# Startup reordering: PE warm-up matmuls, a finer first-chunk schedule, ordered constant loads, two more staging slots, raised evacuation priority and retuned lags

A Trainium2 kernel in Tile, reviewed for correctness before it was run.

## The reference

~~~python
import math
import jax, jax.numpy as jnp
from jax import lax
import numpy as np
D_MODEL = 2048
BATCH = 1
SEQ = 512
DEPTH = 2
GRID_W = 64
CTX_LEN = 256
D_POOL = D_MODEL // 2
D_ATTN = D_MODEL // 2
D_MIX = D_POOL + D_ATTN
POOL_WINDOWS = (2, 4, 8, 16)
N_POOL_GROUPS = len(POOL_WINDOWS)
POOL_GROUP = D_POOL // N_POOL_GROUPS
DIFF_HEAD_DIM = 64
N_DIFF_HEADS = D_ATTN // (2 * DIFF_HEAD_DIM)
V_HEAD_DIM = 2 * DIFF_HEAD_DIM
ROPE_PAIRS = DIFF_HEAD_DIM // 4
ROPE_BASE = 10000.0
Q_BLOCK = 128
EPS = 1e-6
O_POOL_V = 0
O_POOL_G = O_POOL_V + D_POOL
O_Q = O_POOL_G + D_POOL
O_K = O_Q + D_ATTN
O_V = O_K + D_ATTN
O_ATTN_G = O_V + D_ATTN
D_IN = O_ATTN_G + D_ATTN
kernel_name = 'hybrid_pool_diffattn_prefix_block'
def rms_norm(x, w):
    xf = x.astype(jnp.float32)
    y = xf * lax.rsqrt(jnp.mean(xf * xf, axis=-1, keepdims=True) + EPS)
    return (y * w.astype(jnp.float32)).astype(x.dtype)
def adaln_params(cond, w_ada, b_ada):
    mod = jax.nn.silu(cond) @ w_ada + b_ada
    shift, scale, gate = jnp.split(mod, 3, axis=-1)
    return shift[:, None, :], scale[:, None, :], gate[:, None, :]
def multiscale_pool(v, pool_w, pool_scale):
    B, L, _ = v.shape
    vf = v.astype(jnp.float32)
    csum = jnp.concatenate([jnp.zeros((B, 1, D_POOL), jnp.float32), jnp.cumsum(vf, axis=1)], axis=1)
    t = jnp.arange(L)
    outs = []
    for g, w in enumerate(POOL_WINDOWS):
        sl = slice(g * POOL_GROUP, (g + 1) * POOL_GROUP)
        lo = jnp.clip(t - w // 2, 0, L)
        hi = jnp.clip(t + w // 2, 0, L)
        cs = csum[:, :, sl]
        cnt = (hi - lo).astype(jnp.float32)[None, :, None]
        mean = (jnp.take(cs, hi, axis=1) - jnp.take(cs, lo, axis=1)) / cnt
        outs.append(mean - vf[:, :, sl])
    pooled = jnp.stack(outs, axis=2)
    mixed = jnp.einsum('blgc,gcd->blgd', pooled, pool_w.astype(jnp.float32))
    return (mixed.reshape(B, L, D_POOL) * pool_scale.astype(jnp.float32)).astype(v.dtype)
def axial_rope_tables(L, dtype):
    rows = L // GRID_W
    row = jnp.broadcast_to(jnp.arange(rows)[:, None], (rows, GRID_W)).reshape(-1).astype(jnp.float32)
    col = jnp.broadcast_to(jnp.arange(GRID_W)[None, :], (rows, GRID_W)).reshape(-1).astype(jnp.float32)
    inv_freq = ROPE_BASE ** (-jnp.arange(ROPE_PAIRS, dtype=jnp.float32) / ROPE_PAIRS)
    ang_r = row[:, None] * inv_freq
    ang_c = col[:, None] * inv_freq
    shape = (1, L, 1, 1, ROPE_PAIRS)
    cos_r = jnp.cos(ang_r).reshape(shape).astype(dtype)
    sin_r = jnp.sin(ang_r).reshape(shape).astype(dtype)
    cos_c = jnp.cos(ang_c).reshape(shape).astype(dtype)
    sin_c = jnp.sin(ang_c).reshape(shape).astype(dtype)
    return (cos_r, sin_r, cos_c, sin_c)
def rotate_half(x, cos, sin):
    x1, x2 = jnp.split(x, 2, axis=-1)
    return jnp.concatenate([x1 * cos - x2 * sin, x2 * cos + x1 * sin], axis=-1)
def apply_axial_rope(x, tables):
    cos_r, sin_r, cos_c, sin_c = tables
    half = DIFF_HEAD_DIM // 2
    return jnp.concatenate([rotate_half(x[..., :half], cos_r, sin_r),
                            rotate_half(x[..., half:], cos_c, sin_c)], axis=-1)
def diff_attend(q, k, v, lam):
    s = jnp.einsum('bqhnd,bkhnd->bhnqk', q, k).astype(jnp.float32) * (DIFF_HEAD_DIM ** -0.5)
    p = jax.nn.softmax(s, axis=-1)
    a = p[:, :, 0] - lam * p[:, :, 1]
    return jnp.einsum('bhqk,bkhe->bqhe', a.astype(v.dtype), v)
def merge_branches(p, o_attn, lam_init, pool_w, pool_scale, subln_w, w_out):
    B, L = p.shape[:2]
    pool_o = multiscale_pool(p[..., O_POOL_V:O_POOL_G], pool_w, pool_scale) * jax.nn.silu(p[..., O_POOL_G:O_Q])
    attn_o = (rms_norm(o_attn, subln_w).reshape(B, L, D_ATTN) * (1.0 - lam_init)
              * jax.nn.silu(p[..., O_ATTN_G:D_IN]))
    return jnp.concatenate([pool_o, attn_o], axis=-1) @ w_out
def hybrid_layer(x, ctx, c, c_ctx, rope_tables, layer_idx, update_ctx,
                 norm_w, w_ada, b_ada, w_in, pool_w, pool_scale, q_norm_w, k_norm_w,
                 lambda_q1, lambda_k1, lambda_q2, lambda_k2, subln_w, w_out):
    B, L, _ = x.shape
    C = ctx.shape[1]
    f32 = jnp.float32
    lam_init = 0.8 - 0.6 * math.exp(-0.3 * layer_idx)
    lam = (jnp.exp(jnp.sum(lambda_q1.astype(f32) * lambda_k1.astype(f32)))
           - jnp.exp(jnp.sum(lambda_q2.astype(f32) * lambda_k2.astype(f32))) + lam_init)
    shift, scale, gate = adaln_params(c, w_ada, b_ada)
    shift_c, scale_c, gate_c = adaln_params(c_ctx[None, :], w_ada, b_ada)
    h = rms_norm(x, norm_w) * (1 + scale) + shift
    hc = rms_norm(ctx, norm_w) * (1 + scale_c) + shift_c
    ctx_cols = slice(0, D_IN) if update_ctx else slice(O_K, O_ATTN_G)
    base = ctx_cols.start
    pc = hc @ w_in[:, ctx_cols]
    kc = rms_norm(pc[..., O_K - base:O_V - base].reshape(B, C, N_DIFF_HEADS, 2, DIFF_HEAD_DIM), k_norm_w)
    vc = pc[..., O_V - base:O_ATTN_G - base].reshape(B, C, N_DIFF_HEADS, V_HEAD_DIM)
    p = h @ w_in
    q = apply_axial_rope(rms_norm(p[..., O_Q:O_K].reshape(B, L, N_DIFF_HEADS, 2, DIFF_HEAD_DIM), q_norm_w), rope_tables)
    k = apply_axial_rope(rms_norm(p[..., O_K:O_V].reshape(B, L, N_DIFF_HEADS, 2, DIFF_HEAD_DIM), k_norm_w), rope_tables)
    v = p[..., O_V:O_ATTN_G].reshape(B, L, N_DIFF_HEADS, V_HEAD_DIM)
    k_all = jnp.concatenate([kc, k], axis=1)
    v_all = jnp.concatenate([vc, v], axis=1)
    nb = L // Q_BLOCK
    qb = q.reshape(B, nb, Q_BLOCK, N_DIFF_HEADS, 2, DIFF_HEAD_DIM).swapaxes(0, 1)
    o = lax.map(lambda qi: diff_attend(qi, k_all, v_all, lam), qb)
    o = o.swapaxes(0, 1).reshape(B, L, N_DIFF_HEADS, V_HEAD_DIM)
    x_new = x + gate * merge_branches(p, o, lam_init, pool_w, pool_scale, subln_w, w_out)
    if update_ctx:
        qc = rms_norm(pc[..., O_Q:O_K].reshape(B, C, N_DIFF_HEADS, 2, DIFF_HEAD_DIM), q_norm_w)
        oc = diff_attend(qc, kc, vc, lam)
        ctx_new = ctx + gate_c * merge_branches(pc, oc, lam_init, pool_w, pool_scale, subln_w, w_out)
    else:
        ctx_new = ctx
    return x_new, ctx_new
def setup_inputs(seed: int = 0) -> dict:
    key = jax.random.key(seed)
    ks = jax.random.split(key, 18)
    f32 = jnp.float32
    def nrm(k, shape, s):
        return jax.random.normal(k, shape, f32) * s
    def gain(k, shape):
        return 1.0 + 0.02 * jax.random.normal(k, shape, f32)
    return {
        'x': nrm(ks[0], (BATCH, SEQ, D_MODEL), 1.0),
        'c': nrm(ks[1], (BATCH, D_MODEL), 1.0),
        'ctx': nrm(ks[2], (BATCH, CTX_LEN, D_MODEL), 1.0),
        'c_ctx': nrm(ks[3], (D_MODEL,), 1.0),
        'norm_w': gain(ks[4], (DEPTH, D_MODEL)),
        'w_ada': nrm(ks[5], (DEPTH, D_MODEL, 3 * D_MODEL), D_MODEL ** -0.5),
        'b_ada': nrm(ks[6], (DEPTH, 3 * D_MODEL), 0.02),
        'w_in': nrm(ks[7], (DEPTH, D_MODEL, D_IN), D_MODEL ** -0.5),
        'pool_w': nrm(ks[8], (DEPTH, N_POOL_GROUPS, POOL_GROUP, POOL_GROUP), POOL_GROUP ** -0.5),
        'pool_scale': gain(ks[9], (DEPTH, D_POOL)),
        'q_norm_w': gain(ks[10], (DEPTH, DIFF_HEAD_DIM)),
        'k_norm_w': gain(ks[11], (DEPTH, DIFF_HEAD_DIM)),
        'lambda_q1': nrm(ks[12], (DEPTH, DIFF_HEAD_DIM), 0.1),
        'lambda_k1': nrm(ks[13], (DEPTH, DIFF_HEAD_DIM), 0.1),
        'lambda_q2': nrm(ks[14], (DEPTH, DIFF_HEAD_DIM), 0.1),
        'lambda_k2': nrm(ks[15], (DEPTH, DIFF_HEAD_DIM), 0.1),
        'subln_w': gain(ks[16], (DEPTH, V_HEAD_DIM)),
        'w_out': nrm(ks[17], (DEPTH, D_MIX, D_MODEL), D_MIX ** -0.5),
    }
def reference(x, c, ctx, c_ctx, norm_w, w_ada, b_ada, w_in, pool_w, pool_scale,
              q_norm_w, k_norm_w, lambda_q1, lambda_k1, lambda_q2, lambda_k2, subln_w, w_out):
    rope_tables = axial_rope_tables(x.shape[1], x.dtype)
    for l in range(DEPTH):
        x, ctx = hybrid_layer(x, ctx, c, c_ctx, rope_tables, l, l < DEPTH - 1,
                              norm_w[l], w_ada[l], b_ada[l], w_in[l], pool_w[l], pool_scale[l],
                              q_norm_w[l], k_norm_w[l], lambda_q1[l], lambda_k1[l],
                              lambda_q2[l], lambda_k2[l], subln_w[l], w_out[l])
    return x
_drawn_inputs = setup_inputs
def setup_inputs(seed=0):
    import zlib
    import numpy as np
    out = dict(_drawn_inputs(seed))
    spreads = {}
    factors = {'norm_w': 3.982,
     'pool_scale': 6.084,
     'q_norm_w': 8.0,
     'k_norm_w': 8.0,
     'lambda_q1': 3.452,
     'lambda_k1': 2.679,
     'lambda_q2': 3.085,
     'lambda_k2': 4.008,
     'subln_w': 40.231}
    for name, (base, spread) in spreads.items():
        noise = np.random.default_rng([zlib.crc32(name.encode()), seed]).standard_normal(out[name].shape)
        drawn = base * np.exp(spread * noise) if base else spread * noise
        out[name] = __import__('jax').numpy.asarray(drawn.astype(out[name].dtype))
    for name, factor in factors.items():
        out[name] = (out[name] * factor).astype(out[name].dtype)
    return out
~~~

## The kernel before

This version passed the check below.

Parts that the change does not touch are left out, as marked.

~~~python
import math
from contextlib import ExitStack
import concourse.bass as bass
from concourse import mybir
from concourse.masks import make_identity
from concourse._compat import with_exitstack
F32 = mybir.dt.float32
F32R = mybir.dt.float32r
AF = mybir.ActivationFunctionType
ALU = mybir.AluOpType
AX = mybir.AxisListType
PSUM = bass.MemoryType.PSUM
DRAM = bass.MemoryType.DRAM
P = 128
DEPTH = 2
D = 2048
SEQ = 512
CTX = 256
TOK = SEQ + CTX
KC = D // P
NH = 8
HD = 64
GRID_W = 64
EPS = 1e-6
WINDOWS = (2, 4, 8, 16)
XT = SEQ // P
AT = TOK // P
NB = D // 512
PADW = 8
CTX0 = PADW + SEQ + PADW
VPW = CTX0 + CTX + PADW
U_PV, U_PG, U_Q, U_K, U_V, U_AG = 0, 8, 16, 24, 32, 40
@with_exitstack
def tile_hybrid_block(ctx: ExitStack, tc, xt, cc, w_in, w_out, w_sc00, w_sc0, w_sh0, w_mod0, w_mod1, b_col, norm_col,
                      pool_w, pool_scale, qk_w, subln, lams, cos_t, sin_t, edge_t, out):
    nc = tc.nc
    const = ctx.enter_context(tc.tile_pool(name="const", bufs=1))
    hpool = ctx.enter_context(tc.tile_pool(name="hpool", bufs=1))
    wpool = ctx.enter_context(tc.tile_pool(name="wpool", bufs=1))
    dram = ctx.enter_context(tc.tile_pool(name="dram", bufs=1, space=DRAM))
    pmisc = ctx.enter_context(tc.tile_pool(name="pmisc", bufs=2, space=PSUM))
    mring = [0.0, 0.0]
    def misc(name, hold=None):
        mring.pop(0)
        mring.append(clk[0] + (BH if hold is None else hold))
        return pmisc.tile([P, 512], F32, tag="m", name=name)
# ... lines 47 to 49 left out
    def ordered(ins, cost):
        i = ins.ins
        if chain[0] is not None:
            tc.add_manual_dep(i, chain[0].name,
# ... lines 54 to 57 left out
    def behind(ins):
        if chain[0] is not None and PIN:
            tc.add_manual_dep(ins.ins, chain[0].name,
# ... lines 61 to 63 left out
    def queued(ins):
        if last_load[0] is not None:
            tc.add_manual_dep(ins.ins, last_load[0].name,
                              mybir.DependencyInfo(mybir.DependencyClass.NoSync, mybir.DependencyReason.DATA),
                              reason="load order")
        last_load[0] = ins.ins
    def mm(out, a, b, start, stop):
        n = out.free_size()
        if a.dtype == F32R:
# ... lines 73 to 80 left out
    def mm3(out, ah, al, bh, bl, start, stop):
        mm(out, ah, bh, start, False)
        mm(out, ah, bl, False, False)
        mm(out, al, bh, False, stop)
    def transposes(pt, srcs, w=P):
        for j, a in enumerate(srcs):
            ordered(nc.tensor.transpose(pt[:, j * w:(j + 1) * w], a, ident[:a.shape[0], :a.shape[0]]), 0.109)
    def add_side(gen, lag=0.0, bg=False):
        sides.append([gen, clk[0] + lag, bg, True, False])
    def step(s):
        s[4] = True
        try:
            v = next(s[0])
# ... lines 94 to 96 left out
    def tick():
        for s in list(sides):
            if s in sides and not s[4] and s[1] <= clk[0] and (not s[3] or mring[0] <= clk[0]):
                step(s)
    def hurry(bg=False):
        step(min((s for s in sides if (bg or not s[2]) and not s[4]), key=lambda s: s[1]))
    def until(done, bg=False):
        while not done():
            hurry(bg)
    def drain(bg=True):
        while bg and sides:
            step(min(sides, key=lambda s: s[1]))
        while any(not s[2] for s in sides):
            hurry()
    ident = const.tile([P, P], F32, name="ident")
    make_identity(nc, ident)
    ones = const.tile([P, 1], F32, name="ones")
    nc.vector.memset(ones, 1.0)
    csil = const.tile([P, KC, 2], F32, name="csil")
    nc.sync.dma_start(csil, cc)
    ctmp = const.tile([P, KC, 2], F32, tag="ctmp", name="ctmp")
    nc.scalar.activation(ctmp, csil, AF.Exp, scale=-1.0)
# ... lines 119 to 121 left out
    csil32 = wpool.tile([P, KC, 32], F32, tag="ac0", name="csil32")
    nc.gpsimd.memset(csil32, 0.0)
    nc.vector.tensor_scalar(csil32[:, :, :2], csil, 1.0, None, ALU.mult)
    fold = const.tile([P, 2], F32, name="fold")
# ... lines 126 to 128 left out
    def columns(pt, row, n):
        for i in range(n):
            mm(pt[:, 2 * i:2 * i + 2], row[:, i * P:(i + 1) * P], fold, True, True)
    bcol = const.tile([P, DEPTH, KC, 3], F32, name="bcol")
    ncol = const.tile([P, DEPTH, KC], F32, name="ncol")
    edge = const.tile([P, 4, 2, 8], F32, name="edge")
    pscol = const.tile([P, DEPTH, 8], F32, name="pscol")
    slcol = const.tile([P, DEPTH], F32, name="slcol")
    def late_consts():
        nc.sync.dma_start(edge, edge_t.partition_broadcast(P))
        nc.sync.dma_start(pscol, pool_scale)
        nc.sync.dma_start(slcol, subln)
        nc.vector.tensor_scalar(pscol, pscol, 0.5, None, ALU.mult)
        for l in range(DEPTH):
            li = 0.8 - 0.6 * math.exp(-0.3 * l)
            nc.vector.tensor_scalar(slcol[:, l:l + 1], slcol[:, l:l + 1], 0.5 * (1.0 - li), None, ALU.mult)
    csil_d = dram.tile([KC, 2, P], F32, name="csil_d")
    merged_d = dram.tile([DEPTH, KC, P, TOK], F32, name="merged_d")
    attn_d = dram.tile([DEPTH, NH, P, TOK], F32, name="attn_d")
    x1_d = dram.tile([KC, P, SEQ], F32, name="x1_d")
    gcol = [const.tile([P, KC, 2], F32, name=f"gcol{l}") for l in range(DEPTH)]
    known = set()
    hh = [q[:, j] for i in range(KC // 4) for q in [hpool.tile([P, 4, TOK + 2], F32R, tag=f"hh{i}", name=f"hh{i}")]
# ... lines 152 to 157 left out
    def raw_tile(src, n, nm):
        if raws[2:]:
            pool, tag, bufs = raws[2][raws[0] % len(raws[2])]
            raws[0] += 1
            r = pool.tile([P, 512], F32, tag=tag, name=f"wr_{nm}", bufs=bufs)
            queued(nc.sync.dma_start(r[:, :n], src))
            return r[:, :n]
        raws[0] = (raws[0] + 1) % raws[1]
        if raws[0] == 2:
            r = wpool.tile([P, TOK], F32, tag="wx", name=f"wr_{nm}")
        else:
            r = wpool.tile([P, 512], F32, tag="wr", name=f"wr_{nm}", bufs=2)
        nc.sync.dma_start(r[:, :n], src)
        return r[:, :n]
    def load_split(src, nm, pool=None, tags=None):
        r = raw_tile(src, 512, nm)
        if pool:
            h, lo = (pool.tile([P, TOK], F32R, tag=t, name=f"{t}_{nm}")[:, :512] for t in tags)
        else:
            h = wpool.tile([P, 512], F32R, tag="wh", name=f"wh_{nm}", bufs=6)
            lo = wpool.tile([P, 512], F32R, tag="wl", name=f"wl_{nm}", bufs=6)
# ... lines 179 to 182 left out
    modcol = [None, const.tile([P, KC, 2, 2], F32, name="modcol")]
    acol = [const.tile([P, KC, 2], F32, name=f"acol{l}") for l in range(DEPTH)]
    def spread_csil():
        pt = misc("csilT")
        ordered(nc.tensor.transpose(pt[:2 * KC, :P], csil.rearrange("p k c -> p (k c)"), ident), 0.109)
        row = wpool.tile([P, 512], F32, tag="wp", name="csilR")[:2 * KC, :P]
        nc.vector.tensor_scalar(row, pt[:2 * KC, :P], 1.0, None, ALU.mult)
        nc.sync.dma_start(csil_d.rearrange("k c p -> (k c) p"), row)
    def wide_tile(nm):
        return wpool.tile([P, 512], F32, tag="wp", name=nm)
    def mod_sums(nm, srcs, conds, tot, close):
        n = len(srcs)
        part = const.tile([P, 2 * KC, 2], F32, tag="part", name=f"part_{nm}")
        tiles = {}
        def load(i):
            if i < 4 * n:
                w = wpool.tile([P, 512], F32, tag="wa", name=f"sw{nm}_{i}", bufs=2)
# ... lines 200 to 203 left out
        for s in range(4):
            ct = {}
            for c in conds:
                ct[c] = wpool.tile([P, 512], F32, tag=f"ac{c}", name=f"ct{c}_{nm}_{s}")
# ... lines 208 to 232 left out
    def shift_stream(pscore, ap, pace):
        shcol = const.tile([P, KC, 2], F32, tag="ctmp", name="shcol")
# ... lines 235 to 237 left out
        def load():
            i = len(tiles)
            if i < total:
                pool, tag, bufs = ring[i % len(ring)]
                w = pool.tile([P, 2, 256], F32, tag=tag, name=f"wsh{i}", bufs=bufs)
# ... lines 243 to 247 left out
        acc = pscore.tile([P, 4, 512], F32, tag="sc", name="shacc")
        for b in range(4):
# ... lines 250 to 257 left out
            row = wpool.tile([P, 512], F32, tag="wp", name=f"shr{b}")
            nc.scalar.activation(row, acc[:, b], AF.Copy)
            yield pace
            pt = misc(f"sht{b}")
            columns(pt, row, 4)
            k = 4 * b
            nc.vector.tensor_tensor(shcol[:, k:k + 4], pt[:, :8].rearrange("p (k c) -> p k c", c=2),
                                    bcol[:, 0, k:k + 4, 0].unsqueeze(2).to_broadcast([P, 4, 2]), ALU.add)
            for j in range(k, k + 4):
                split(shcol[:, j, :], hh[j][:, TOK:], hl[j][:, TOK:])
            yield -0.1
        tables[0] = layer_tables(0)
    def scale_shift():
        m = modcol[1].rearrange("p k i c -> p (k i) c")
        def close(j):
            k = j // 2
            v = modcol[1][:, k:k + 2]
            nc.vector.tensor_tensor(v, v, bcol[:, 1, k:k + 2, :2].unsqueeze(3).to_broadcast([P, 2, 2, 2]), ALU.add)
            nc.vector.scalar_tensor_tensor(acol[1][:, k:k + 2], v[:, :, 1, :], 1.0,
                                           ncol[:, 1, k:k + 2].unsqueeze(2).to_broadcast([P, 2, 2]), ALU.add, ALU.mult)
        yield from mod_sums("ss", [w_mod1[j % 2, j // 2] for j in range(2 * KC)], (0, 1), m, close)
        known.add("mod1")
    def gate_columns(l, conds):
        src = w_mod1[2] if l else w_mod0
        cs = slice(conds[0], conds[-1] + 1)
        yield from mod_sums(f"g{l}", [src[j] for j in range(KC)], conds, gcol[l], lambda j: None)
        nc.vector.tensor_tensor(gcol[l][:, :, cs], gcol[l][:, :, cs],
                                bcol[:, l, :, 2].unsqueeze(2).to_broadcast([P, KC, len(conds)]), ALU.add)
        known.add(("gate", l))
    def inv_root(dst, v, t, ssum, n):
# ... lines 288 to 293 left out
    def small_inv_root(dst, ssum, n, nm):
        w = dst.shape[1]
        v = const.tile([P, w], F32, tag=f"ira{w}", name=f"ira_{nm}")
        t = const.tile([P, w], F32, tag=f"irb{w}", name=f"irb_{nm}")
        inv_root(dst, v, t, ssum, n)
    def layer_tables(l):
        cos = wpool.tile([P, XT, HD], F32, tag="ac0", name=f"cos{l}")
        sin = wpool.tile([P, XT, HD], F32, tag="ac1", name=f"sin{l}")
        nc.sync.dma_start(cos, cos_t)
        nc.sync.dma_start(sin, sin_t)
        tabs = []
        for i, nm in enumerate("qk"):
            w = const.tile([P, HD], F32, tag=f"{nm}w", name=f"{nm}w{l}")
            nc.sync.dma_start(w, qk_w[l, i, :].partition_broadcast(P))
            C = const.tile([P, XT, HD], F32, tag=f"{nm}C", name=f"{nm}C{l}")
            S = const.tile([P, XT, HD], F32, tag=f"{nm}S", name=f"{nm}S{l}")
            nc.vector.tensor_tensor(C, cos, w.unsqueeze(1).to_broadcast([P, XT, HD]), ALU.mult)
            for d in range(0, HD, 16):
                o = d + 16 if d % 32 == 0 else d - 16
                nc.gpsimd.tensor_tensor(S[:, :, d:d + 16], sin[:, :, d:d + 16],
                                        w[:, o:o + 16].unsqueeze(1).to_broadcast([P, XT, 16]), ALU.mult)
            tabs.append((w, C, S))
        lt = wpool.tile([P, 4, HD], F32, tag="wa", name=f"lt{l}", bufs=2)
        nc.sync.dma_start(lt, lams[l].partition_broadcast(P))
        lp = wpool.tile([P, 512], F32, tag="wp", name=f"lp{l}")[:, :2 * HD].rearrange("p (i d) -> p i d", d=HD)
        nc.vector.tensor_tensor(lp, lt[:, 0:4:2, :], lt[:, 1:4:2, :], ALU.mult)
        ls = const.tile([P, 2], F32, tag="ls", name=f"ls{l}")
        nc.vector.tensor_reduce(ls, lp, AX.X, ALU.add)
        nc.scalar.activation(ls, ls, AF.Exp)
        nlam = const.tile([P, 1], F32, tag="nlam", name=f"nlam{l}")
# ... lines 324 to 327 left out
    def phase_in(l):
# ... lines 329 to 334 left out
        def open_pj():
            pools["pj"] = psum.enter_context(tc.tile_pool(name=f"pj{l}", bufs=2, space=PSUM, reuse_waits="tile"))
            return pools["pj"]
        def open_sc():
            pools["sc"] = psum.enter_context(tc.tile_pool(name=f"sc{l}", bufs=1, space=PSUM, reuse_waits="tile"))
            return pools["sc"]
        ap = None
        def open_ap():
            nonlocal ap
            ap = stack.enter_context(tc.tile_pool(name=f"at{l}", bufs=1, reuse_waits="tile"))
# ... lines 345 to 352 left out
        def prep(u):
            with tc.high_priority(offset=20000):
                return [load_split(w_in[l, u, q], f"i{l}_{u}_{q}") for q in range(4)]
        def unit(u, wt, halves, evac, ready=None):
            for t0, tn in halves:
                if ready and t0:
                    until(ready, True)
                ps = pools["pj"].tile([P, 512], F32, tag="pj", name=f"pj{l}_{u}_{t0}")
                for k in range(KC):
                    wh, wl = wt[k // 4]
                    s = slice((k % 4) * P, (k % 4 + 1) * P)
                    mm3(ps[:, :tn], wh[:, s], wl[:, s], hh[k][:, t0:t0 + tn], hl[k][:, t0:t0 + tn], k == 0, k == KC - 1)
                    tick()
                evac(ps[:, :tn], t0, tn)
        gates = {}
        def shifted(make, use=None):
            bias, waiting = [], []
            def ev(ps, t0, tn):
                waiting.append((ps, t0))
                if not bias:
                    if t0 == 0:
                        return
                    bias.append(const.tile([P, 2], F32, tag="bias", name="bias", bufs=3))
                    nc.scalar.activation(bias[0], ps[:, CTX:CTX + 2], AF.Copy)
                    bias.append(make())
                while waiting:
                    ps, t0 = waiting.pop(0)
                    n, c = (SEQ, 0) if t0 == 0 else (CTX, 1)
                    d = bias[1][:, t0:t0 + n]
                    nc.vector.tensor_tensor(d, ps[:, :n], rstd[0][:, t0:t0 + n], ALU.mult)
                    nc.scalar.activation(d, d, AF.Identity, bias=bias[0][:, c:c + 1])
                    if use:
                        use(d, t0)
            return ev
        def gate_evac(key):
# ... lines 388 to 390 left out
            else:
                tag = "G1" if odd else "G0"
            def make():
                gates[key] = ap.tile([P, TOK], F32, tag=tag, name=f"G{l}_{key}")
                return gates[key]
            def silu(d, t0):
                t = ap.tile([P, 512], F32, tag="tmp", name=f"th{key}_{t0}", bufs=2)[:, :d.shape[1]]
                nc.scalar.activation(t, d, AF.Tanh, scale=0.5)
                nc.vector.scalar_tensor_tensor(d, t, 1.0, d, ALU.add, ALU.mult)
            def ev(ps, t0, tn):
                if t0 == 0:
                    make()
                g = gates[key]
                nc.scalar.activation(g[:, t0:t0 + tn], ps, AF.Tanh, scale=0.5)
                nc.vector.scalar_tensor_tensor(g[:, t0:t0 + tn], g[:, t0:t0 + tn], 1.0, ps, ALU.add, ALU.mult)
            return shifted(make, silu) if full else ev
        banks_of = {6: ((0, 4), (4, 6)), 4: ((0, 4),)}
        def tok_view(src):
            return src[:, :TOK].rearrange("p (t n d) -> p t n d", n=2, d=HD)
        def qk_prep(h, which, src, nt, sst):
# ... lines 411 to 413 left out
            for b0, b1 in banks_of[nt]:
                pt = misc(f"qt{nm}_{b0}", HO[l][0] if b0 == 0 else HO[l][1])
                transposes(pt, [src[:, t * P:(t + 1) * P] for t in range(b0, b1)])
                n = b1 - b0
                pv = pt[:, :n * P]
                sq = ap.tile([P, 512], F32, tag="tmp", name=f"sq{nm}_{b0}", bufs=2)
# ... lines 420 to 423 left out
                if b0 == 0:
                    t2 = ap.tile([P, XT, 2, HD], F32, tag="tmp", name=f"t2{nm}", bufs=2)
# ... lines 426 to 441 left out
        def feat_q(x, h, q):
            q += [ap.tile([P, TOK], F32R, tag=f"q{n}", name=f"q{n}_{l}_{h}") for n in range(2)]
# ... lines 444 to 450 left out
        def feat_k(x, h, k):
            k += [ap.tile([P, TOK], F32R, tag=tg, name=f"k{n}_{l}_{h}") for n, tg in enumerate(("k0", "G1"))]
            kl = ap.tile([P, TOK], F32R, tag="kl", name=f"kl{l}_{h}")
# ... lines 454 to 464 left out
        def prep_q(h, src):
            sst = ap.tile([P, AT, 2, 2], F32, tag="sst", name=f"sst{l}_{h}", bufs=2)
# ... lines 467 to 470 left out
        def prep_k(h, src):
# ... lines 472 to 475 left out
            rs = ap.tile([P, AT * 4], F32, tag="rs", name=f"rs{nm}", bufs=2)
# ... lines 477 to 480 left out
            nsc = ap.tile([P, AT, 2], F32, tag="nsc", name=f"nsc{nm}", bufs=2)
            psc = ap.tile([P, AT, 2], F32, tag="psc", name=f"psc{nm}", bufs=2)
# ... lines 483 to 486 left out
        def attention(h, qf, kf, vf):
# ... lines 488 to 494 left out
            def values_in():
                until(lambda: h == 0 or ("V", h - 1) in freed)
                for n, tg in enumerate(("vh", "vl")):
                    v2.append(ap.tile([P, AT, P], F32R, tag=tg, name=f"{tg}{nm}"))
# ... lines 499 to 506 left out
            r1 = ap.tile([P, AT], F32, tag="r1", name=f"r1{nm}", bufs=2)
# ... lines 508 to 511 left out
            def scores(qt):
                k0, kn = key_range(qt // 2)
                ps = pools["sc"].tile([P, 2, 1024], F32, tag="sc", name=f"sc{nm}_{qt}")
# ... lines 515 to 526 left out
                st = ap.tile([P, 8], F32, tag="st", name=f"st{nm}_{qt}", bufs=3)
                nc.vector.tensor_reduce(st[:, 0:2], ps[:, :, :nk], AX.X, ALU.max)
                nc.vector.tensor_tensor(st[:, 0:2], st[:, 0:2], nsc[:, qt, :], ALU.mult)
                p1 = ap.tile([P, TOK], F32, tag="p1", name=f"p1{nm}_{qt}", bufs=2)
                p2 = ap.tile([P, TOK], F32, tag="p2", name=f"p2{nm}_{qt}")
# ... lines 532 to 539 left out
            def values(pr):
                if pr == 0:
                    until(lambda: h == 0 or ("O", h - 1) in freed)
                    o_t.append(ap.tile([P, VPW], F32, tag="op", name=f"o{nm}"))
# ... lines 544 to 546 left out
                ah = ap.tile([P, AT, 256], F32R, tag="ah", name=f"ah{nm}_{pr}")
                al = ap.tile([P, AT, 256], F32R, tag="al", name=f"al{nm}_{pr}")
# ... lines 549 to 571 left out
        def tail_of(h, nm, values, o_t, r1):
# ... lines 573 to 576 left out
            oss = ap.tile([P, AT], F32, tag="oss", name=f"oss{nm}", bufs=2)
            ors = ap.tile([P, nqt], F32, tag="ors", name=f"ors{nm}", bufs=2)
            on = o_sb[:, :TOK].rearrange("p (t e) -> p t e", e=P)
            for b0, b1 in banks_of[nqt]:
# ... lines 581 to 585 left out
                sq = ap.tile([P, 512], F32, tag="tmp", name=f"osq{nm}_{b0}", bufs=2)
# ... lines 587 to 598 left out
            if h in stored:
                for b0, b1 in banks_of[nqt]:
                    n, ts = (b1 - b0) * P, slice(b0 * P, b1 * P)
                    r = ap.tile([P, 512], F32, tag="tmp", name=f"grl{nm}_{b0}", bufs=2)
# ... lines 603 to 620 left out
        def attn_gate(h):
            G = gates[h]
# ... lines 623 to 626 left out
            for b0, b1 in banks_of[nqt]:
                n, ts = (b1 - b0) * P, slice(b0 * P, b1 * P)
                r = ap.tile([P, 512], F32, tag="tmp", name=f"orl{l}_{h}_{b0}", bufs=2)
# ... lines 630 to 632 left out
        def pool_front(g, cch, vp, ph, pl):
# ... lines 634 to 638 left out
            while step < w:
                nxt = ap.tile([P, VPW], F32, tag="fv" if step in (1, 4) else "op", name=f"s{nm}_{step}")
# ... lines 641 to 654 left out
        def pool_evac(vp):
            def ev(ps, t0, tn):
                for s0, sn, d0 in ((PADW, SEQ, 0), (CTX0, CTX, SEQ)):
                    a, b = max(t0, d0), min(t0 + tn, d0 + sn)
# ... lines 659 to 667 left out
        def pool_mix(g, ph, pl, pw):
            wh, wl = pw
            for dch in range(2):
                if full:
                    i = 2 * g + dch
                    M = ap.tile([P, TOK], F32, tag=mix_tags[i], name=f"M{i}")
                else:
                    G = gates[f"p{g}_{dch}"]
# ... lines 676 to 704 left out
        def before(i):
            kind, j = seq[i]
            if kind in ("q", "k", "v"):
                phase[0] = 1
                def make():
                    until(lambda: not j or (kind, j - 1) in freed)
                    st[kind] = ap.tile([P, VPW], F32, tag=f"f{kind}", name=f"f{kind}{l}_{j}")
                    return st[kind]
                def ev(ps, t0, tn):
                    if t0 == 0:
                        make()
# ... lines 716 to 719 left out
            if kind == "pv":
                vp = ap.tile([P, VPW], F32, tag=("fq", "fk", "G0", "G1")[j if full and j < 4 else j % 2], name=f"vp{l}_{j}")
# ... lines 722 to 727 left out
        def after(i):
# ... lines 729 to 738 left out
            elif kind == "pv":
                g, c = j // 2, j % 2
                if c == 0:
                    until(lambda: not full or g < 2 or 2 * g - 3 in mixed)
                    if full and g % 2 == 1:
                        for nm, tags in (("ph", ("k0", "vl")), ("pl", ("p1", "p1"))):
                            st[nm] = [ap.tile([P, TOK], F32R, tag=t, name=f"{nm}{l}_{g}{i}", bufs=2 if t == "p1" else 1)
                                      for i, t in enumerate(tags)]
                    else:
                        for nm, t in (("ph", "ah"), ("pl", "al")):
                            x = ap.tile([P, 2, TOK], F32R, tag=t, name=f"{nm}{l}_{g}")
                            st[nm] = [x[:, 0], x[:, 1]]
                pool_front(j // 2, j % 2, st["vp"], st["ph"], st["pl"])
            elif full:
                until(lambda: j in mixed)
                G = gates[f"p{j // 2}_{j % 2}"]
                nc.gpsimd.tensor_tensor(G, G, mixed[j], ALU.mult)
                nc.sync.dma_start(merged_d[l, j], G)
            if kind == ("pv" if full else "pg") and j % 2 == 1:
                with tc.high_priority(offset=20000):
                    pw = load_split(pool_w[l, j // 2], f"pw{l}_{j // 2}")
                add_side(pool_mix(j // 2, st["ph"], st["pl"], pw), SH[2] if full else LS[l][8])
        def run(first):
            wts = {}
            for i in range(first, len(seq)):
                for n in (i, i + 1):
                    if n < len(seq) and n not in wts:
                        wts[n] = prep(units[n])
                kind = seq[i][0]
                ev = before(i)
                if full and seq[i] == ("pg", 0):
                    unit(units[i], wts.pop(i), first_biased, ev, lambda: 0 in tables)
                else:
                    unit(units[i], wts.pop(i), halves(kind), ev)
                after(i)
                if i == (seq.index(("pg", 0)) if full else first):
                    add_side(bg_stream(l), 0.0, True)
            until(lambda: ("s", NH - 1) in freed)
            psum.close()
        return stack, open_ap, open_pj, open_sc, before, after, run, units, prep
# ... lines 779 to 784 left out
    def startup(ap, pj, su, units, finish):
        sqs = ap.tile([P, VPW], F32, tag="op", name="xsum")[:, :TOK]
        xT = []
        def load_x(c):
            if c < KC // 2 - 1:
                pair = hpool.tile([P, 2, TOK], F32, tag=f"hl{c + 1}", name=f"xT{c}")
                xs = [pair[:, 0], pair[:, 1]]
            else:
                xs = [ap.tile([P, TOK], F32, tag=t, name=f"xT{c}_{t}") for t in ("fv", "kl")]
            for k in (2 * c, 2 * c + 1):
                queued(nc.sync.dma_start(xs[k % 2], xt[k]))
            xT.extend(xs)
        def squares(c):
            for k in (2 * c, 2 * c + 1):
                if k == 0:
                    nc.scalar.activation(sqs, xT[0], AF.Square)
                    continue
                sq = ap.tile([P, TOK], F32, tag="p1", name=f"xsq{k}", bufs=2)
                nc.scalar.activation(sq, xT[k], AF.Square)
                (nc.gpsimd if k in XS else nc.vector).tensor_tensor(sqs, sqs, sq, ALU.add)
        rc = const.tile([P, AT], F32, name="rstdC")
        banks = ((0, 4), (4, 6))
        def norm_root():
            with tc.high_priority(offset=2000):
                pc = misc("ssq")
                for t in range(AT):
                    mm(pc[:, t:t + 1], sqs[:, t * P:(t + 1) * P], ones, True, True)
                small_inv_root(rc, pc[:, :AT], D, "x")
        def norm_spread():
            rstd[0] = wpool.tile([P, TOK], F32, tag="wx", name="rstd")
            with tc.high_priority(offset=2000):
                wide = wpool.tile([P, 512], F32, tag="wp", name="wide")[:, :P]
                nc.gpsimd.memset(wide, 1.0)
                dg = ap.tile([P, AT, P], F32, tag="p1", name="dg", bufs=2)
                nc.vector.tensor_tensor(dg, ident.unsqueeze(1).to_broadcast([P, AT, P]),
                                        rc.unsqueeze(2).to_broadcast([P, AT, P]), ALU.mult)
                for b0, b1 in banks:
                    pb = misc(f"rsb{b0}")
                    n = (b1 - b0) * P
                    mm(pb[:, :n], wide, dg[:, b0:b1].rearrange("p t q -> p (t q)"), True, True)
                    if b0 == 0:
                        nc.scalar.activation(rstd[0][:, :n], pb[:, :n], AF.Copy)
                    else:
                        nc.vector.tensor_scalar(rstd[0][:, b0 * P:], pb[:, :n], 1.0, None, ALU.mult)
        rows = {}
        short = ["q0", "q1", "k0"]
        taken = [0]
        pairs = {}
        def front(s, one=None):
            ps = misc(f"ads{s}_{one}")
            k0, cn = 0, P if s == 0 else 256
            cuts = {0: ((8, "ah"), (8, "al")), 1: ((6, None), (6, None), (4, None)),
                    None: ((5, "ah"), (3, None), (5, "al"), (3, None))}[one]
            for n, tag in cuts:
                if tag is None:
                    tag = short[taken[0] % 3]
                    taken[0] += 1
                w = ap.tile([P, n, cn], F32, tag=tag, name=f"ws{s}_{one}_{k0}")
                queued(nc.sync.dma_start(w, (w_sc0[s - 1] if s else w_sc00[one])[:, k0:k0 + n, :]))
                for k in range(k0, k0 + n):
                    vec(ps[:, :cn], k, w[:, k - k0, :], k < 4, k >= KC - 4)
                k0 += n
            rows[s, one] = wpool.tile([P, 512], F32, tag="wp" if (one if s == 0 else s % 2 == 0) else "ac1", name=f"adr{s}_{one}")[:, :cn]
            nc.scalar.activation(rows[s, one], ps[:, :cn], AF.Copy)
        def fin(c, one=None):
            with tc.high_priority(offset=1000):
                ks = [2 * c, 2 * c + 1] if one is None else [2 * c + one]
                n = len(ks)
                kr = slice(ks[0], ks[-1] + 1)
                a = acol[0][:, kr]
                pt = misc(f"adt{c}_{one}")
                columns(pt, rows[c, one], n)
                nc.vector.tensor_tensor(a, pt[:, :2 * n].rearrange("p (k c) -> p k c", c=2),
                                        bcol[:, 0, kr, 1].unsqueeze(2).to_broadcast([P, n, 2]), ALU.add)
                nc.vector.scalar_tensor_tensor(a, a, 1.0, ncol[:, 0, kr].unsqueeze(2).to_broadcast([P, n, 2]),
                                               ALU.add, ALU.mult)
                if c not in pairs:
                    pairs[c] = hpool.tile([P, 2, TOK + 2], F32R, tag=f"hl{c}", name=f"hl{c}")
                for k in ks:
                    hl[k] = pairs[c][:, k % 2]
                    for i, ts in enumerate((slice(0, SEQ), slice(SEQ, TOK))):
                        sc = acol[0][:, k, i:i + 1]
                        nc.scalar.activation(hh[k][:, ts], xT[k][:, ts], AF.Copy, scale=sc)
                        nc.vector.scalar_tensor_tensor(hl[k][:, ts], xT[k][:, ts], sc, hh[k][:, ts].bitcast(F32),
                                                       ALU.mult, ALU.subtract)
        accs = [pj.tile([P, 512], F32, tag="pj", name=f"su{i}") for i in range(2)]
        accs += [su.tile([P, 512], F32, tag=f"su{i}", name=f"su{i}") for i in range(2, 6)]
        outs = [(accs[u], accs[4 + u // 2][:, (u % 2) * CTX:(u % 2 + 1) * CTX]) for u in range(4)]
        wts = {}
        raws.append([(wpool, "wr", 2), (wpool, "wr", 2), (ap, "p2", 1), (ap, "tmp", 2), (ap, "tmp", 2)])
        def load_q(q):
            for u in range(4):
                tags = None if u < 3 else (("G0", "vl"), ("G1", "vh"))[q % 2]
                wts[u, q] = load_split(w_in[0, units[u], q], f"s{u}_{q}", ap if tags else None, tags)
        def load_half(i):
            s = slice(256 * i, 256 * i + 256)
            for u in range(4):
                if not i:
                    wts[u, 0] = [wpool.tile([P, 512], F32R, tag=t, name=f"{t}_s{u}_0", bufs=6) if u < 3 else
                                 ap.tile([P, TOK], F32R, tag=g, name=f"{g}_s{u}_0")[:, :512]
                                 for t, g in (("wh", "G0"), ("wl", "vl"))]
                r = raw_tile(w_in[0, units[u], 0, :, s], 256, f"s{u}_0_{i}")
                split(r, wts[u, 0][0][:, s], wts[u, 0][1][:, s])
        def proj(c, ks=(0, 1), us=range(4)):
            for k in (2 * c + i for i in ks):
                s = slice((k % 4) * P, (k % 4 + 1) * P)
# ... lines 891 to 895 left out
                        tick()
                    yield
        def consts():
            nc.sync.dma_start(bcol, b_col)
            nc.sync.dma_start(ncol, norm_col)
        def more_consts():
            late_consts()
        done = []
        def finish_units():
            raws[:] = [0, 2]
            for us in ((0, 1), (2, 3)):
                yield from proj(7, (-1, 0, 1), us)
                if us[0] == 0:
                    norm_spread()
                for u in us:
                    finish(u, list(zip(outs[u], ((0, SEQ), (SEQ, CTX)))))
        todo = {"f": front, "A": lambda c: proj(c, (0,)), "B": lambda c: proj(c, (1,)), "F": fin, "q": load_q,
                "K": finish_units, "N": norm_root, "x": load_x, "s": squares, "c": consts,
                "d": more_consts, "a": spread_csil, "h": load_half, "g": lambda i: front(0, i), "G": lambda i: fin(0, i),
                "C": lambda c: proj(c, (1,), (0, 1)), "E": lambda c: proj(c, (1,), (2, 3))}
        for step_ in SS.split():
            gens = []
            for t in step_.split("|"):
                g = todo[t[0]](*[int(t[1:])] if t[1:] else [])
                if g is not None:
                    gens.append(g)
            while gens:
                gens = [g for g in gens if next(g, gens) is not gens]
    def spread_row(rc, n, nm):
        wide = wpool.tile([P, 512], F32, tag="wp", name=f"wide{nm}")[:, :P]
        nc.gpsimd.memset(wide, 1.0)
        dg = wpool.tile([P, 512], F32, tag="wa", name=f"dg{nm}", bufs=2).rearrange("p (t q) -> p t q", q=P)[:, :n]
        nc.vector.tensor_tensor(dg, ident.unsqueeze(1).to_broadcast([P, n, P]), rc.unsqueeze(2).to_broadcast([P, n, P]), ALU.mult)
        pb = misc(f"rsb{nm}", 30.0)
        mm(pb[:, :n * P], wide, dg.rearrange("p t q -> p (t q)"), True, True)
        return pb
    def normalise(X, ssum, t0, tn, c):
        nm = f"n{t0}"
        n = tn // P
        with tc.high_priority(offset=30000):
            pc = misc(f"ssq{nm}")
            for t in range(n):
                mm(pc[:, t:t + 1], ssum[:, t0 + t * P:t0 + (t + 1) * P], ones, True, True)
            rc = const.tile([P, n], F32, tag=f"rc{n}", name=f"rc{nm}")
            small_inv_root(rc, pc[:, :n], D, nm)
        yield -NL[c][1]
        with tc.high_priority(offset=30000):
            pb = spread_row(rc, n, nm)
        ts = slice(t0, t0 + tn)
        last = None
        def in_order(ins):
            nonlocal last
            if last is not None:
                tc.add_manual_dep(ins.ins, last.name,
# ... lines 950 to 964 left out
    def phase_out(l, ap_stack):
# ... lines 966 to 971 left out
        pob = sob.enter_context(tc.tile_pool(name=f"ob{l}", bufs=1, space=PSUM, reuse_waits="tile"))
# ... lines 973 to 980 left out
        def bank(u, t0):
            tag = ((1, 5)[u % 2] if t0 else (0, 2, 3, 4)[u % 4]) if full else u % 6
            return pob.tile([P, 512], F32, tag=f"ob{tag}", name=f"ob{l}_{u}_{t0}")
        def evac(u, t0, tn, o, cut=1):
            hp, c = st["hp"], 1 if t0 else 0
            xr = hp.tile([P, 512], F32, tag="xr", name=f"xr{l}_{u}_{t0}", bufs=2)
            nc.sync.dma_start(xr[:, :tn], xt[u, :, t0:t0 + tn] if full else x1_d[u])
            y = hp.tile([P, 512], F32, tag="y", name=f"y{l}_{u}_{t0}", bufs=2 if full else 3)
# ... lines 989 to 1022 left out
        for k in range(KC):
# ... lines 1024 to 1032 left out
            elif k < KC - OT:
                for j in range(AH) if k == AH else ():
                    first_four(j, [u for u in range(4) if u not in ahead])
                first_four(k, range(4))
        ap_stack.close()
        hp = st["hp"] = shp.enter_context(tc.tile_pool(name=f"xo{l}", bufs=1, reuse_waits="tile"))
        if full:
            st["X"] = [hp.tile([P, TOK], F32, tag=f"X{u}", name=f"X{u}") for u in range(KC)]
            st["ssum"] = hp.tile([P, TOK], F32, tag="ssum", name="ssum")
# ... lines 1042 to 1052 left out
        for u in range(4, KC - LATE if full else KC):
            w = [weights(u, q) for q in range(4)]
            for t0, tn in spans:
                part(u, t0, tn, w, 2 if not full and u == KC - 1 else 1)
        if not full:
            shp.close()
            sob.close()
# ... lines 1060 to 1066 left out
        for u in range(KC - 2, KC - LATE - 1, -1):
            w = [weights(u, q, "c") for q in range(4)]
            part(u, SEQ, CTX, w)
        until(lambda: "n0" in known)
        sob.close()
        add_side(normalise(st["X"], st["ssum"], SEQ, CTX, 1), NL[1][0])
        return shp
    XS = [1, 4, 9, 10, 11, 12, 14]
    LQ = [[1.5, 1.2, 1.2, 1.2, 3.0, 1.7, 2.4, 4.0, 5.0], [1.12, 1.2, 1.2, 1.2, 3.0, 1.0, 1.2, 4.0, 5.0]]
    LA = [2.54, 3.5, 2.79, 4.0]
    TAIL = [3, 4]
    HO = [[3.4, 1.8, 2.2, 3.0, 2.0], [3.4, 1.8, 2.2, 3.0, 2.0]]
    BH = 1.6
    SS = ("g0 c x0 g1 h0 G0 A0 G1 C0 s0 f1 x1 h1 E0 F1 A1 s1 f2 x2 q1 C1 F2 E1 a A2 s2 f3 x3 C2 F3 E2 A3 s3 f4 x4 q2 C3 F4 E3 "
          "A4 s4 f5 x5 d C4 F5 E4 A5 s5 f6 x6 q3 C5 F6 E5 f7 x7 s6 A6 F7 s7 N K")
    BP = [1,3]
    MODE = ['DPD', 'DPP', 'PPD']
    PIN = int("1")
    OT = 2
    NL = [[2.4, 3.0], [12.0, 12.0]]
    AH = 3
    LATE = 2
    N1 = 4
    SH = [1.7, 6.0, 30.18]
    LS = [[6.7, 3.4, 3.2, 1.5, 1.5, 1.5, 1.5, 14.0, 4.0, 2.0, 1.5, 1.0, 5.0], [6.7, 3.4, 3.2, 1.5, 1.5, 1.5, 1.5, 14.0, 4.0, 2.0, 1.5, 1.0, 5.0]]
# ... lines 1092 to 1099 left out
    with tc.tile_pool(name="su", bufs=1, space=PSUM, reuse_waits="tile") as su:
        startup(ap, pj, su, units, finish)
    add_side(shift_stream(open_sc(), ap, SH[0]), 0.0, True)
    run(4)
    raws[1] = 3
# ... lines 1105 to 1108 left out
    def load_first(i, q):
        with tc.high_priority(offset=40000):
            return load_split(w_in[1, units[i], q], f"i1_{units[i]}_{q}")
    more = ExitStack()
    sf = more.enter_context(tc.tile_pool(name="sf", bufs=1, space=PSUM, reuse_waits="tile"))
    accs = [pj.tile([P, 512], F32, tag="pj", name=f"pjf{i}") if i < 2 else
            sf.tile([P, 512], F32, tag=f"sf{i}", name=f"pjf{i}") for i in range(N1)]
    def first_units(i, k):
        if (i, k // 4) not in wts:
            wts[i, k // 4] = load_first(i, k // 4)
        wh, wl = wts[i, k // 4]
# ... lines 1120 to 1139 left out
def _arrays(inputs):
# ... lines 1141 to 1163 left out
    col = np.tile(np.arange(GRID_W), rows).astype(np.float32)
# ... lines 1165 to 1178 left out
def build(nc, arrays):
    import concourse.tile as tile
    args = [nc.dram_tensor(f"in_{n}", a.shape, mybir.dt.from_np(a.dtype), kind="ExternalInput").ap()
            for n, a in arrays.items()]
    o = nc.dram_tensor("out_0", (KC, P, SEQ), F32, kind="ExternalOutput").ap()
# ... lines 1184 to 1194 left out
~~~

## The change

The change shortens the start of layer 0 and tightens its later phases. Dummy matmuls on a zeroed tile keep the PE busy while the first weights arrive. The first x pair is loaded in two parts, and the first projections are split by unit so that they start sooner. Constant and rope-table loads join the ordered load chain so that they do not overtake critical loads, and adaLN weight staging rotates over five slots instead of three. Evacuation of the biased units gets a higher priority, and a few side-stream lags are retuned.

~~~diff
--- before.py
+++ after.py
@@ -111,8 +111,10 @@
     ident = const.tile([P, P], F32, name="ident")
     make_identity(nc, ident)
     ones = const.tile([P, 1], F32, name="ones")
     nc.vector.memset(ones, 1.0)
+    warm = wpool.tile([P, 512], F32, tag="wa", name="warm", bufs=2)
+    nc.vector.memset(warm[:, :256], 0.0)
     csil = const.tile([P, KC, 2], F32, name="csil")
     nc.sync.dma_start(csil, cc)
     ctmp = const.tile([P, KC, 2], F32, tag="ctmp", name="ctmp")
     nc.scalar.activation(ctmp, csil, AF.Exp, scale=-1.0)
@@ -134,11 +136,11 @@
     edge = const.tile([P, 4, 2, 8], F32, name="edge")
     pscol = const.tile([P, DEPTH, 8], F32, name="pscol")
     slcol = const.tile([P, DEPTH], F32, name="slcol")
     def late_consts():
-        nc.sync.dma_start(edge, edge_t.partition_broadcast(P))
-        nc.sync.dma_start(pscol, pool_scale)
-        nc.sync.dma_start(slcol, subln)
+        queued(nc.sync.dma_start(edge, edge_t.partition_broadcast(P)))
+        queued(nc.sync.dma_start(pscol, pool_scale))
+        queued(nc.sync.dma_start(slcol, subln))
         nc.vector.tensor_scalar(pscol, pscol, 0.5, None, ALU.mult)
         for l in range(DEPTH):
             li = 0.8 - 0.6 * math.exp(-0.3 * l)
             nc.vector.tensor_scalar(slcol[:, l:l + 1], slcol[:, l:l + 1], 0.5 * (1.0 - li), None, ALU.mult)
@@ -298,14 +300,14 @@
         inv_root(dst, v, t, ssum, n)
     def layer_tables(l):
         cos = wpool.tile([P, XT, HD], F32, tag="ac0", name=f"cos{l}")
         sin = wpool.tile([P, XT, HD], F32, tag="ac1", name=f"sin{l}")
-        nc.sync.dma_start(cos, cos_t)
-        nc.sync.dma_start(sin, sin_t)
+        queued(nc.sync.dma_start(cos, cos_t))
+        queued(nc.sync.dma_start(sin, sin_t))
         tabs = []
         for i, nm in enumerate("qk"):
             w = const.tile([P, HD], F32, tag=f"{nm}w", name=f"{nm}w{l}")
-            nc.sync.dma_start(w, qk_w[l, i, :].partition_broadcast(P))
+            queued(nc.sync.dma_start(w, qk_w[l, i, :].partition_broadcast(P)))
             C = const.tile([P, XT, HD], F32, tag=f"{nm}C", name=f"{nm}C{l}")
             S = const.tile([P, XT, HD], F32, tag=f"{nm}S", name=f"{nm}S{l}")
             nc.vector.tensor_tensor(C, cos, w.unsqueeze(1).to_broadcast([P, XT, HD]), ALU.mult)
             for d in range(0, HD, 16):
@@ -313,9 +315,9 @@
                 nc.gpsimd.tensor_tensor(S[:, :, d:d + 16], sin[:, :, d:d + 16],
                                         w[:, o:o + 16].unsqueeze(1).to_broadcast([P, XT, 16]), ALU.mult)
             tabs.append((w, C, S))
         lt = wpool.tile([P, 4, HD], F32, tag="wa", name=f"lt{l}", bufs=2)
-        nc.sync.dma_start(lt, lams[l].partition_broadcast(P))
+        queued(nc.sync.dma_start(lt, lams[l].partition_broadcast(P)))
         lp = wpool.tile([P, 512], F32, tag="wp", name=f"lp{l}")[:, :2 * HD].rearrange("p (i d) -> p i d", d=HD)
         nc.vector.tensor_tensor(lp, lt[:, 0:4:2, :], lt[:, 1:4:2, :], ALU.mult)
         ls = const.tile([P, 2], F32, tag="ls", name=f"ls{l}")
         nc.vector.tensor_reduce(ls, lp, AX.X, ALU.add)
@@ -378,10 +380,11 @@
                 while waiting:
                     ps, t0 = waiting.pop(0)
                     n, c = (SEQ, 0) if t0 == 0 else (CTX, 1)
                     d = bias[1][:, t0:t0 + n]
-                    nc.vector.tensor_tensor(d, ps[:, :n], rstd[0][:, t0:t0 + n], ALU.mult)
-                    nc.scalar.activation(d, d, AF.Identity, bias=bias[0][:, c:c + 1])
+                    with tc.high_priority(offset=EV):
+                        nc.vector.tensor_tensor(d, ps[:, :n], rstd[0][:, t0:t0 + n], ALU.mult)
+                        nc.scalar.activation(d, d, AF.Identity, bias=bias[0][:, c:c + 1])
                     if use:
                         use(d, t0)
             return ev
         def gate_evac(key):
@@ -784,8 +787,13 @@
             yield from gate_columns(1, (0,))
     def startup(ap, pj, su, units, finish):
         sqs = ap.tile([P, VPW], F32, tag="op", name="xsum")[:, :TOK]
         xT = []
+        def load_first_x(k):
+            if not k:
+                pair = hpool.tile([P, 2, TOK], F32, tag="hl1", name="xT0")
+                xT.extend((pair[:, 0], pair[:, 1]))
+            queued(nc.sync.dma_start(xT[k], xt[k]))
         def load_x(c):
             if c < KC // 2 - 1:
                 pair = hpool.tile([P, 2, TOK], F32, tag=f"hl{c + 1}", name=f"xT{c}")
                 xs = [pair[:, 0], pair[:, 1]]
@@ -826,9 +834,9 @@
                         nc.scalar.activation(rstd[0][:, :n], pb[:, :n], AF.Copy)
                     else:
                         nc.vector.tensor_scalar(rstd[0][:, b0 * P:], pb[:, :n], 1.0, None, ALU.mult)
         rows = {}
-        short = ["q0", "q1", "k0"]
+        short = ["q0", "q1", "k0", "fq", "fk"]
         taken = [0]
         pairs = {}
         def front(s, one=None):
             ps = misc(f"ads{s}_{one}")
@@ -836,11 +844,14 @@
             cuts = {0: ((8, "ah"), (8, "al")), 1: ((6, None), (6, None), (4, None)),
                     None: ((5, "ah"), (3, None), (5, "al"), (3, None))}[one]
             for n, tag in cuts:
                 if tag is None:
-                    tag = short[taken[0] % 3]
+                    tag = short[taken[0] % 5]
                     taken[0] += 1
-                w = ap.tile([P, n, cn], F32, tag=tag, name=f"ws{s}_{one}_{k0}")
+                    w = ap.tile([P, VPW if tag[0] == "f" else TOK], F32, tag=tag, name=f"ws{s}_{one}_{k0}")
+                    w = w[:, :n * cn].rearrange("p (n c) -> p n c", c=cn)
+                else:
+                    w = ap.tile([P, n, cn], F32, tag=tag, name=f"ws{s}_{one}_{k0}")
                 queued(nc.sync.dma_start(w, (w_sc0[s - 1] if s else w_sc00[one])[:, k0:k0 + n, :]))
                 for k in range(k0, k0 + n):
                     vec(ps[:, :cn], k, w[:, k - k0, :], k < 4, k >= KC - 4)
                 k0 += n
@@ -895,10 +906,10 @@
                             k == 0 and (t0 == 0 or u % 2 == 0), k == KC - 1 and (t0 == 0 or u % 2 == 1))
                         tick()
                     yield
         def consts():
-            nc.sync.dma_start(bcol, b_col)
-            nc.sync.dma_start(ncol, norm_col)
+            queued(nc.sync.dma_start(bcol, b_col))
+            queued(nc.sync.dma_start(ncol, norm_col))
         def more_consts():
             late_consts()
         done = []
         def finish_units():
@@ -908,9 +919,15 @@
                 if us[0] == 0:
                     norm_spread()
                 for u in us:
                     finish(u, list(zip(outs[u], ((0, SEQ), (SEQ, CTX)))))
-        todo = {"f": front, "A": lambda c: proj(c, (0,)), "B": lambda c: proj(c, (1,)), "F": fin, "q": load_q,
+        def keep_warm(n):
+            pt = misc(f"warm{n}")
+            for _ in range(n):
+                mm(pt[:, :256], warm[:, :P], warm[:, :256], True, True)
+        one_unit = lambda i, u: lambda c: proj(c, (i,), (u,))
+        todo = {"D": lambda c: proj(c, (0,), (0, 1)), "J": one_unit(0, 2), "L": one_unit(0, 3), "P": one_unit(1, 2),
+                "R": one_unit(1, 3), "w": keep_warm, "y": load_first_x, "f": front, "A": lambda c: proj(c, (0,)), "B": lambda c: proj(c, (1,)), "F": fin, "q": load_q,
                 "K": finish_units, "N": norm_root, "x": load_x, "s": squares, "c": consts,
                 "d": more_consts, "a": spread_csil, "h": load_half, "g": lambda i: front(0, i), "G": lambda i: fin(0, i),
                 "C": lambda c: proj(c, (1,), (0, 1)), "E": lambda c: proj(c, (1,), (2, 3))}
         for step_ in SS.split():
@@ -1071,21 +1088,22 @@
         sob.close()
         add_side(normalise(st["X"], st["ssum"], SEQ, CTX, 1), NL[1][0])
         return shp
     XS = [1, 4, 9, 10, 11, 12, 14]
-    LQ = [[1.5, 1.2, 1.2, 1.2, 3.0, 1.7, 2.4, 4.0, 5.0], [1.12, 1.2, 1.2, 1.2, 3.0, 1.0, 1.2, 4.0, 5.0]]
-    LA = [2.54, 3.5, 2.79, 4.0]
+    LQ = [[1.5, 1.2, 1.2, 2.0, 5.0, 1.7, 2.4, 4.0, 5.0], [1.12, 1.2, 1.2, 1.2, 3.0, 1.0, 1.2, 4.0, 5.0]]
+    LA = [3.3, 3.2, 2.79, 4.0]
     TAIL = [3, 4]
     HO = [[3.4, 1.8, 2.2, 3.0, 2.0], [3.4, 1.8, 2.2, 3.0, 2.0]]
     BH = 1.6
-    SS = ("g0 c x0 g1 h0 G0 A0 G1 C0 s0 f1 x1 h1 E0 F1 A1 s1 f2 x2 q1 C1 F2 E1 a A2 s2 f3 x3 C2 F3 E2 A3 s3 f4 x4 q2 C3 F4 E3 "
+    SS = ("w5 g0 c y0 h0 y1 G0 w4 D0 g1 J0 G1 L0 C0 s0 f1 x1 h1 P0 F1 R0 A1 s1 f2 x2 q1 C1 F2 E1 a A2 s2 f3 x3 C2 F3 E2 A3 s3 f4 x4 q2 C3 F4 E3 "
           "A4 s4 f5 x5 d C4 F5 E4 A5 s5 f6 x6 q3 C5 F6 E5 f7 x7 s6 A6 F7 s7 N K")
     BP = [1,3]
     MODE = ['DPD', 'DPP', 'PPD']
     PIN = int("1")
     OT = 2
     NL = [[2.4, 3.0], [12.0, 12.0]]
     AH = 3
+    EV = 22000
     LATE = 2
     N1 = 4
     SH = [1.7, 6.0, 30.18]
     LS = [[6.7, 3.4, 3.2, 1.5, 1.5, 1.5, 1.5, 14.0, 4.0, 2.0, 1.5, 1.0, 5.0], [6.7, 3.4, 3.2, 1.5, 1.5, 1.5, 1.5, 14.0, 4.0, 2.0, 1.5, 1.0, 5.0]]
~~~

## The check

The check is the build for the chip, then a run in the instruction-level simulator with its race detector on. The run must end, and the outputs must be finite and agree with the reference within bounds. The ways it can end:

A. it passes
B. a data race: two accesses to the same memory (SBUF, PSUM or DRAM) that nothing orders, a PSUM bank conflict among them
C. a semaphore race: a wait that different increments can meet, or an increment or clear that is not ordered with a wait and can change what the wait sees
D. deadlock or hang: instructions wait on each other for ever, whether the build finds the cycle, the simulator stops, or the run times out
E. NaN or inf turns up in an output or on the way
F. wrong values: finite, but they differ from the reference by more than the check allows
G. a read of memory that was never written or still holds another tile's data, or an access out of bounds
H. the build refuses the kernel: no space, an operand or instruction that the hardware rules do not allow, or a check of the builder such as low-precision accumulation
I. the chip stops the program with an error

## The review, before the run

**Coverage of the new schedule.** `A0` covered k=0 for units 0–3. It becomes `D0` (units 0,1), `J0` (unit 2) and `L0` (unit 3). `E0` (k=1, units 2,3) becomes `P0` and `R0`, and `C0` is unchanged. Each (k, unit) pair still occurs once, and k=13 is still taken by `proj(7, (-1, 0, 1), us)`. The new `todo` keys D, J, L, P, R, w, y collide with no old key.

**PSUM accumulation.** Units 2 and 3 share the CTX bank `accs[5]`. The start flag is `k == 0 and (t0 == 0 or u % 2 == 0)`, so unit 2 must clear the bank before unit 3 writes. `J0` precedes `L0`, and `ordered` pins PE order. The Trainium skill's PSUM page says a start clears the whole bank over the written quadrants, so the reverse order would have lost a partial sum. `D0` keeps unit 0 before unit 1 in `accs[4]`. Safe.

**Inputs before use.** `y0` creates the pair and loads `xT[0]`; `y1` loads `xT[1]`. `G0` reads only k=0 and `G1` comes after `y1`. `x1` then appends indices 2 and 3. `h0` supplies weight columns 0:256, which is k=0 and 1, enough for D, J, L, C, P and R. `h1` precedes `A1`. The pair sits in tag `hl1`, and its last readers (`G0`, `G1`, `s0`) precede `F1`, which reuses `hl1`.

**Warm tile.** `warm[:, :256]` is memset, and `warm[:, :P]` and `warm[:, :256]` are all that is read. Its `wa` slot has two buffers and no other visible user before `lt0`. The `misc` result is never read, so its release depends only on PE work. The next owner's first write is also by the PE, in order. Two banks suffice, since each earlier `misc` tile has its readers earlier in the code.

**Staging slots.** With `cn` = 128 the cuts 6,6,4 need at most 768 columns; with `cn` = 256 a cut of 3 needs 768. `TOK` is 768 and `VPW` is 8+512+8+256+8 = 792, so every view fits. Rotation: g1 takes q0,q1,k0; f1 fq,fk; f2 q0,q1; f3 k0,fq; f4 fk,q0; f5 q1,k0; f6 fq,fk; f7 q0,q1. In the visible code the next use of fq and fk is `vp` for pool units 0 and 1, inside `K`, after every `front`. The last x pair uses `fv` and `kl`, so there is no clash. Columns 768:792 are never read from the staging tile.

**Load chain.** `queued` adds only NoSync order, all on the sync engine and in code order. It deadlocks only if a queued load waits for a slot whose release needs a later queued load.
- `bcol`, `ncol`, `edge`, `pscol`, `slcol` have their own slots.
- - `cos0` waits for `csil32` in `ac0`, and `sin0` for the last holder of `ac1`. Their visible uses come before the tables, which close `shift_stream`.
- `lt0` takes `wa` after `warm`.
- Over-subscribed weight prefetch (8 `wh` tiles for 6 slots) is a real out-of-order case, but after `raws[:] = [0, 2]` those loads use plain `dma_start`, outside the chain.
- For layer 1 the call site is not shown. It would have to fall while a `mod_sums` stream is half done, with that stream's loads also queued, to close a cycle. `bg_stream` seems to hold only gate columns and `scale_shift`, and layer 1 needs mod1 first.

**Evacuation priority.** `EV` is assigned before any evacuation runs. Priority moves ready instructions only; data dependencies and first-write order per tag remain. `use(d, t0)` still follows through its dependency on `d`.

**Numerics.** No arithmetic changes. The warm products are zeros in a bank whose next group begins with a start flag.

**Least trust.** The new `LQ` and `LA` values change how side generators interleave during attention, and so the order of `tmp`, `sc` and `m` tiles. Much of that code is not shown. Guards such as `until(lambda: h == 0 or ("V", h - 1) in freed)` cover the long-lived tiles, so the remaining risk is a slot deadlock found at build.

A 83%, B 2%, C 1%, D 8%, E 1%, F 2%, G 1%, H 2%, I 0%.

Forecast: A

## The result

The version passed the check. It also gave the right result on a Trainium2 chip.

## Which parts matter

Each of these was run through the same check:

- the change without its part at lines 302 to 307 (from `nc.sync.dma_start(cos, cos_t)`) of the kernel before: passed the check

## Why

The version passed the check, and the same change without its part at lines 302 to 307 (the rope tables and `qk_w`) passed too. Chaining those loads is therefore neither needed for correct values nor harmful. `queued` adds only a `NoSync` edge between loads on one engine, and the data dependencies still order each load against its users.

**First projections.** Units 2 and 3 share one PSUM bank for the context columns, because `outs` gives both `accs[4 + u // 2]`, which is `accs[5]`. The start flag there is `k == 0 and (t0 == 0 or u % 2 == 0)`, so only unit 2 clears the bank. The schedule places `J0` (unit 2) before `L0` (unit 3). On the chip, with the two swapped, unit 3 would write its k = 0 product and unit 2 would then clear the written-bits. Unit 3's k = 1 matmul would overwrite instead of add, giving a finite wrong value there (not run). `D0`, `J0`, `L0` together cover what `A0` did, and `C0`, `P0`, `R0` cover k = 1, so no product is dropped or doubled.

**Split x load.** `y0` makes the pair and loads `xT[0]`, and `y1` loads `xT[1]`. `G0` reads only k = 0, and `G1` stands after `y1`. With `y1` after `G1`, `fin` would read half of a pair that no instruction had yet written (not run). The pair lies in `hl1`. Its last readers, up to `s0`, come before `F1`, which takes that tag again.

**Staging slots.** The rotating cuts need at most 6 × 128 or 3 × 256 = 768 columns. `TOK` is 768 and `VPW` is 792, so both views fit. The new tags `fq` and `fk` have no visible long-lived holder during startup: their next visible owners are the `vp` tiles, after every `front`.

A tag such as `op` would have been a bad choice. `xsum` is first written at `s0` and last read by `norm_root` (`N`), which comes after every x load. A later `front` load waiting for that slot would stand in the chain ahead of x loads that `N` needs, so nothing could advance (not run).

**Load chain for layer 0.** In code order, `csil32` holds `ac0`, and the last odd `front` row is the last printed holder of `ac1` before the tables. The row's readers are in `startup`. Those of `csil32` are in left-out lines, which may include the loop of `shift_stream`. `cos0` and `sin0` come after that loop, and `shift_stream` is added only after `startup` returns. As far as the printed lines show, their waits therefore depend only on loads already ahead of them. The weight prefetch asks for eight `wh` tiles from six slots, but `raws[:] = [0, 2]` takes it off the chain first.

**Warm-up.** The memset covers `warm[:, :256]`, and the matmuls read columns 0 to 127 and 0 to 255 only. Widening the moving operand to 512 columns would read bytes never written (not run). The output goes to an ordinary `misc` bank, so no ninth bank is needed, and no later code reads it.

**Evacuation.** `EV` changes priority, not dependencies. The activation reads the `d` that `tensor_tensor` wrote, and `use(d, t0)` reads it after that.

**Not settled.** Only one part was removed on its own. The warm-up, the five-slot rotation, `EV` and the new `LQ` and `LA` values were not run separately. The caller of the layer 1 tables and much of the attention code are in left-out lines, so for those the passing run is the evidence. No run shows a time, so no speed gain is shown.

## On a chip

This version gave the right result on a Trainium2 chip, so the simulator's pass was borne out. Whether the dummy matmuls really warm the PE clock is still open: the Trainium skill's page on TensorE says that clock follows a free-running activity window, and no timing is shown.

## The review in hindsight

The forecast of A was right. The deciding step was to replay the new schedule string token by token: "`J0` precedes `L0`", `G1` after `y1`, and the last readers of `hl1` before `F1`. The slot count, 768 columns against 768 and 792 with the full rotation listed, closed the other likely fault.

One step leaned on something not printed. "`ordered` pins PE order" is shown for `transposes`, but the lines of `mm` that would show it there are left out, so the review should have marked that as an inference.

The 8% on deadlock was placed fairly. The doubt about layer 1's chained loads could not be closed from the visible lines, and the run without the chained table loads shows that this part did not decide the outcome.

## What to carry to other kernels

When a schedule is cut into finer steps, list every (k, unit) pair again and check which matmul carries the start flag in each shared PSUM bank, since a start clears the written-bits of the whole bank over the quadrants it writes. When loads join an ordered chain, check for each that its slot is released by work needing only loads ahead of it. When a staging ring takes in new tags, count the columns against the slot and find the owners of each tag before and after.
